# A change to a kernel

A Trainium2 kernel in Tile. Each change is traced through the code before it is run; then its result is given, and at the end why.

## The inputs

From the reference program:

~~~python
D_MODEL = 1024
BATCH = 1
SEQ = 256
DEPTH = 2
HEAD_DIM = 64
N_HEADS = 4
BRANCH_WIDTH = N_HEADS * HEAD_DIM
N_BRANCHES = 4
Q_BLOCK = 128
RMS_EPS = 1e-6
DSW_PATTERNS = ((128, 1), (512, 4), (2048, 16))
MLA_Q_RANK = 192
MLA_KV_RANK = 128
MLA_NOPE_DIM = 64
MLA_ROPE_DIM = 32
MLA_V_DIM = 64
ROPE_THETA = 10000.0
NSA_CMP_BLOCK = 32
NSA_CMP_STRIDE = 16
NSA_CMP_HIDDEN = 128
NSA_SEL_BLOCK = 64
NSA_TOP_N = 16
NSA_WINDOW = 512
NSA_KV_DIM = 64
NSA_FORCE_SCORE = 1e9
N_ALIBI_HEADS = 8
D_IN = sum(w for _, w in IN_SPLITS)
N_MIXERS = 2
N_ATTN_LAYERS = (DEPTH + 1) // 2
N_RWKV_LAYERS = DEPTH // 2
DA_HEADS = 8
DA_HEAD_DIM = D_MODEL // (2 * DA_HEADS)
DA_QBLOCK = 128
RMS_EPS_2 = 1e-5
RW_HEAD = 64
RW_HEADS = D_MODEL // RW_HEAD
RW_DECAY_LORA = max(32, int(round(1.8 * D_MODEL ** 0.5 / 32)) * 32)
RW_AAA_LORA = max(32, int(round(1.8 * D_MODEL ** 0.5 / 32)) * 32)
RW_MV_LORA = max(32, int(round(1.3 * D_MODEL ** 0.5 / 32)) * 32)
RW_GN_EPS = 64e-5
MOE_GROUPS = 4
def setup_inputs(seed=0):
    out = dict(first_inputs(seed))
    for name, value in second_inputs(seed + 1).items():
        if name != "x":
            out[name + "_2"] = value
    return out
def setup_inputs(seed=0):
    import zlib
    import numpy as np
    out = dict(_drawn_inputs(seed))
    spreads = {}
    factors = {'mla_q_norm': 7.563,
     'mla_kv_norm': 4.418,
     'nsa_b1': 8.0,
     'nsa_b2': 6.786,
     'b_merge': 8.0,
     'attn_subln_g_2': 6.259,
     'rw_w1_2': 8.0,
     'rw_w2_2': 8.0,
     'rw_a0_2': 5.66,
     'rw_k_k_2': 8.0,
     'rw_k_a_2': 7.034,
     'rw_lnx_g_2': 22.492,
     'rw_lnx_b_2': 24.318,
     'moe_rg_b_2': 8.0,
     'moe_re_b_2': 8.0}
    for name, (base, spread) in spreads.items():
        noise = np.random.default_rng([zlib.crc32(name.encode()), seed]).standard_normal(out[name].shape)
        drawn = base * np.exp(spread * noise) if base else spread * noise
        out[name] = __import__('jax').numpy.asarray(drawn.astype(out[name].dtype))
    for name, factor in factors.items():
        out[name] = (out[name] * factor).astype(out[name].dtype)
    return out
~~~

## The kernel

This version passes the check below. Parts that the changes do not touch are left out, as marked.

~~~python
import math
from contextlib import ExitStack
import numpy as np
import concourse.bass as bass
import concourse.tile as tile
from concourse import mybir
F32 = mybir.dt.float32
F32R = mybir.dt.float32r
I32 = mybir.dt.int32
AF = mybir.ActivationFunctionType
OP = mybir.AluOpType
AX = mybir.AxisListType
# ... lines 13 to 39 left out
def _block1_layer(inp, l):
# ... lines 41 to 46 left out
    cat = lambda *n: np.concatenate([cols[i] if isinstance(i, str) else i for i in n], axis=1)
# ... lines 48 to 50 left out
    small = np.concatenate([
        wuq[:128], np.concatenate([wuq[128:], z(64, 384)]), ukv,
        np.concatenate([inp["nsa_w2"][l, i] for i in (0, 0, 1, 1)], axis=1),
        z(128, 512)], axis=1)
# ... lines 55 to 63 left out
    for i in range(4):
        ch[f"br{i}"] = _kn(inp["w_branch"][l, i]).reshape(128, 2048)
# ... lines 66 to 76 left out
    vec[:64, V1["qn"] + 1] = qn[128:]
    put("kvn", inp["mla_kv_norm"][l][:, None])
    put("b1", np.ascontiguousarray(inp["nsa_b1"][l].T))
    b2 = inp["nsa_b2"][l]
# ... lines 81 to 87 stand in the diff
DBG = None
def _tables():
    t = np.arange(S)
    slopes = (2.0 ** (-8.0 * (np.arange(8) + 1) / 8)).astype(np.float32)
    p = np.arange(128)[:, None]
    d = p + 128 - np.arange(256)[None, :]
    blocks, off = [], 0
    def add(name, a):
        nonlocal off
        a = np.ascontiguousarray(a, np.float32).reshape(128, -1)
        C1[name] = (off, a.shape[1])
        blocks.append(a)
        off += a.shape[1]
    add("ident", np.eye(128))
# ... lines 102 to 110 left out
    cb = np.full((128, 4, 2, 32), NEG)
    for h in range(4):
        for tt in range(2):
            for n in range(15):
                dist = tt * 128 + np.arange(128) - (n * 16 + 31)
                cb[:, h, tt, n] = np.where(dist >= 0, slopes[1::2][h] * dist, NEG)
    add("cmp", cb)
    inv = (10000.0 ** (-np.arange(16, dtype=np.float32) / np.float32(16))).astype(np.float32)
    ang = t.astype(np.float32)[:, None] * inv[None]
    c, s = np.cos(ang), np.sin(ang)
    rc = np.concatenate([c, c], axis=1).reshape(2, 128, 32).transpose(1, 0, 2)
    rs = np.concatenate([-s, s], axis=1).reshape(2, 128, 32).transpose(1, 0, 2)
# ... lines 123 to 127 left out
    return np.concatenate(blocks, axis=1)
# ... lines 129 to 131 left out
def _rwkv_layer(inp):
# ... lines 133 to 144 left out
    vec = np.concatenate([_col(g(n).reshape(-1)) for n in ("mu", "w0", "a0", "k_k", "k_a", "r_k")], axis=1)
    return [ch[n] for n in NAMES_R], vec
C3 = {}
def _tables3():
    blocks, off = [], 0
    def add(name, a):
        nonlocal off
        a = np.ascontiguousarray(a, np.float32).reshape(128, -1)
        C3[name] = (off, a.shape[1])
        blocks.append(a)
        off += a.shape[1]
    s, t = np.arange(128)[:, None] % 64, np.arange(64)[None, :]
    strict, incl = (s < t) * 1.0, (s <= t) * 1.0
    add("gm0", np.concatenate([strict, incl], axis=1))
    add("gm1", np.concatenate([incl, strict], axis=1))
# ... lines 160 to 166 left out
    add("restart", np.broadcast_to((np.arange(256) % 64 != 0)[None], (128, 256)))
    add("head", np.arange(128)[:, None] // 64 == np.arange(2)[None])
# ... lines 169 to 172 left out
    return np.concatenate(blocks, axis=1)
def _attn_layer(inp):
    w = inp["attn_w_qkv_2"][0]
    wo = inp["attn_w_o_2"][0]
    un = lambda w, j: _kn(w[:, 256 * j:256 * j + 256]).reshape(128, 2048)
    ws = {"q": w[:, :D], "k": w[:, D:2 * D], "v": w[:, 2 * D:], "wo": wo}
    ch = {f"{n}{i}": un(a, i) for n, a in ws.items() for i in range(4)}
# ... lines 180 to 188 stand in the diff
    blocks, off = [], 0
    def add(name, a):
        nonlocal off
        a = np.ascontiguousarray(a, np.float32).reshape(128, -1)
        C2[name] = (off, a.shape[1])
        blocks.append(a)
        off += a.shape[1]
    p, c = np.arange(128)[:, None], np.arange(128)[None, :]
    add("before", p < c)
    add("slot", np.broadcast_to(c - SHIFT, (128, 128)))
    add("i32", np.broadcast_to(np.arange(32)[None], (128, 32)))
    add("pe", np.broadcast_to(p, (128, 32)))
# ... lines 201 to 214 stand in the diff
    out = {}
    wd, v1 = [], []
    for l in range(2):
        ch, vec = _block1_layer(inp, l)
        wd += ch
        v1.append(vec)
# ... lines 221 to 227 left out
    rows = {"fng": inp["final_norm_g"]}
    for l in range(2):
        for n in ("ln1_g", "ln1_b", "ln2_g", "ln2_b"):
            rows[f"{n}{l}"] = inp[n + "_2"][l]
    rows["lnx_g"], rows["lnx_b"] = inp["rw_lnx_g_2"][0], inp["rw_lnx_b_2"][0]
    out["rows"] = np.stack([rows[n] for n in ROWS])
# ... lines 234 to 237 left out
    for l in range(2):
        rw.append(_kn(np.concatenate([inp["moe_rg_w_2"][l], inp["moe_re_w_2"][l]], axis=1)).reshape(128, 288))
# ... lines 240 to 243 left out
    out["rw"] = np.concatenate(rw + [b], axis=1)
# ... lines 245 to 250 left out
    out["tab"] = _tables()
    out["vec1"] = np.concatenate(v1, axis=1)
    out["wd"] = np.stack(wd)
    return out
class K:
    def __init__(self, ctx, tc, A):
        self.tc, self.nc, self.A = tc, tc.nc, A
# ... lines 258 to 260 left out
        self.ring = pool("ring", NR_A)
        self.res = pool("res", 1)
        self.ps = None
        nt = A["tab"].shape[1]
# ... lines 265 to 267 left out
    def dbg(self, name, ap):
        if DBG is None:
            return
        shape = list(ap.shape)
        d = self.nc.dram_tensor("dbg_" + name, shape, F32, kind="ExternalOutput").ap()
        DBG.append("dbg_" + name)
        self.nc.sync.dma_start(d, ap)
    def tab(self, name):
        o, n = C1[name]
        return self.tabt[:, o:o + n]
    def pst(self, shape, dtype, name, tag, bufs=None):
        tag = self.pstags.get(tag, tag)
        return self.ps.tile(shape, dtype, name=name, tag=tag, bufs=self.psbufs[tag])
    def use_psum(self, pool, bufs, tags={}):
        self.ps, self.psbufs, self.pstags = pool, bufs, tags
    def mm_ps(self, name="mm"):
# ... lines 284 to 290 stand in the diff
    def layer_norm(self, pool, u, g, b, x):
        nc = self.nc
        st = pool.tile([128, 2, 2, 6], F32, name="lnst", tag="lnst")
# ... lines 294 to 299 left out
        for t in range(2):
            nc.vector.tensor_scalar(u[:, t, :], u[:, t, :], mv[:, t, 0:1], r[:, t:t + 1], op0=OP.subtract, op1=OP.mult)
            nc.vector.tensor_mul(u[:, t, :], u[:, t, :], g)
            nc.vector.tensor_add(x[:, t, :], u[:, t, :], b)
    def load(self, i):
        w = self.ring.tile([128, 2048], F32, name="w", tag="w")
        self.nc.sync.dma_start(w, self.A["wd"][i])
        return w
    def split(self, pool, src, n, tag, bufs, shape=None):
# ... lines 309 to 312 left out
        nc.scalar.copy(v(hi), src)
        nc.vector.tensor_sub(v(lo), src, v(hi.bitcast(F32)))
# ... lines 315 to 317 left out
    def units(self, seq):
        names, order, made = [n for n, _ in seq], [], {}
        start = {}
        def reach(p):
            while len(order) <= p and len(start) < len(names):
                n, mk = seq[len(start)]
                start[n] = len(order)
                order.extend(mk())
        def part(p):
# ... lines 327 to 342 left out
        (sh, sl), (mh, ml) = st, mv
        nc.tensor.matmul(out, sh, mh, start=start, stop=False, skip_group_check=True)
        nc.tensor.matmul(out, sh, ml, start=False, stop=False, skip_group_check=True)
# ... lines 346 to 375 left out
    def split_T(self, pool, src, g, name, bufs=1):
# ... lines 377 to 379 left out
        ident = self.ident
# ... lines 381 to 415 left out
def transpose_p(k, pool, p, bufs=2):
    nc = k.nc
    ps = k.pst([128, 512], F32, name="ptp", tag="t")
# ... lines 419 to 434 left out
def block1_layer(k, P, l, x):
    nc, tc = k.nc, k.tc
    if True:
        vec = k.vec1[:, NV1 * l:NV1 * l + NV1]
        v = lambda name, n, o=0: vec[:, V1[name] + o:V1[name] + o + n]
        tb = k.tab
# ... lines 441 to 462 left out
        seq = []
# ... lines 464 to 469 left out
        def fm_unit(c, name, scale=None):
# ... lines 471 to 516 left out
        ys = {}
# ... lines 518 to 526 left out
        def gate(i):
# ... lines 528 to 534 left out
            yh = P.tile([128, 2, 256], F32R, name=f"yh{i}", tag="yh", bufs=3)
            yl = P.tile([128, 2, 256], F32R, name=f"yl{i}", tag="yl", bufs=3)
# ... lines 537 to 562 left out
        for h in range(4):
            j, b = h // 2, 64 * (h % 2)
            sp = scores(k, aq[b:b + 64, j, :], ak[b:b + 64, j, :])
            p, _ = softmax_unit(k, P, sp, tb(f"a{h}"), None)
# ... lines 567 to 604 left out
        for h2 in range(2):
            tp = k.pst([128, 2, 256], F32, name="tp", tag="t")
# ... lines 607 to 622 left out
        for h in range(4):
            j, b = h // 2, 64 * (h % 2)
            sp = scores(k, bq[j][0:96, h % 2, :], bk[j][0:96, h % 2, :])
            p, _ = softmax_unit(k, P, sp, tb("causal"), None)
# ... lines 627 to 635 left out
        for w in range(2):
            src = kcp[64 * w:64 * w + 64, 1, :]
# ... lines 638 to 641 left out
        pos = v("pos", 64).rearrange("p (i j s) -> p i j s", i=2, s=2)
        for i in range(2):
            ir = slice(64 * i, 64 * i + 64)
            src = kcp[ir, 0, :].rearrange("p (n j s) -> p j n s", n=16, s=2)
# ... lines 646 to 661 left out
        nc.scalar.activation(U3, U3, AF.Tanh, scale=math.sqrt(2.0 / math.pi))
# ... lines 663 to 714 left out
        for h in range(4):
            j, b = h // 2, 64 * (h % 2)
            for w in range(2):
# ... lines 718 to 721 left out
                p, _ = softmax_unit(k, P, sp, tb(f"c{h}"), gt)
# ... lines 723 to 735 left out
        for h2 in range(2):
# ... lines 737 to 747 left out
            for h in (2 * h2, 2 * h2 + 1):
# ... lines 749 to 756 left out
                nc.tensor.matmul(zp[:, 128:256], tb("nones"), e[:, 256:384], start=False, stop=True,
                                 skip_group_check=True)
                nc.tensor.matmul(zp[:, 256:384], tb("tri"), e[:, 256:384], start=False, stop=True,
                                 skip_group_check=True)
# ... lines 761 to 792 left out
def attn_layer(k, P, x):
# ... lines 794 to 816 left out
    for i in range(4):
        ps = k.mm_ps()
        k.fm(ps, unit(f"q{i}"), xT)
        q = P.tile([128, 2, 256], F32, name="q", tag="fm", bufs=6)
        nc.scalar.activation(q, ps, AF.Copy, scale=-0.125)
        ps = k.mm_ps()
# ... lines 823 to 825 left out
        if i % 2 == 0:
            for h in range(2):
# ... lines 828 to 830 left out
                nc.scalar.copy(v, ps)
                vs[i + h] = v
        v = vs[i]
        for j in range(2):
            h = 2 * i + j
            pm = []
            for c in range(2):
# ... lines 838 to 840 left out
                if c == 1:
                    gt = nlam.to_broadcast([128, 2])
                pm.append(softmax_unit(k, P, sp, causal, gt, norm=(c == 0)))
            (p0, _), (p1, r1) = pm
            for s_, (a, b) in enumerate(((0, 256), (256, 384))):
# ... lines 846 to 857 left out
    for t in range(2):
        o3 = os_[:, t, :].rearrange("p (h e) -> p h e", h=8)
        nc.vector.tensor_mul(o3, o3, r[:, t, :, None].to_broadcast([128, 8, 128]))
    oT = k.split_T(P, os_, sub, "xT")
    g, b = k.row(P, "ln1_g0"), k.row(P, "ln1_b0")
    u = P.tile([128, 2, D], F32, name="u", tag="os")
    for u4 in range(4):
        ps = k.mm_ps()
        k.tm(ps, unit(f"wo{u4}"), oT)
# ... lines 867 to 888 stand in the diff
        self.nload = 0
        self.w = {}
    def unit(self, src):
        k, i = self.k, self.nload % (NR_A + NR_B + NR_C)
        self.nload += 1
        pool, tag, n = (k.ring, "w", NR_A) if i < NR_A else (k.ring2, "w2", NR_B) if i < NR_A + NR_B else (self.P, "w3", NR_C)
        w = pool.tile([128, 2048], F32, name="w", tag=tag, bufs=n)
        k.nc.sync.dma_start(w, src)
        return w
    def load(self, r, e):
        we = self.k.A["we"]
# ... lines 900 to 903 left out
    def tab(self, name):
        o, n = C2[name]
        return self.t2[:, o:o + n]
    def route(self):
        k, P, x, nc = self.k, self.P, self.x, self.k.nc
        tb = self.tab
# ... lines 910 to 916 stand in the diff
            ps = k.mm_ps()
            for j in range(2):
                kk = 2 * k2 + j
# ... lines 920 to 925 stand in the diff
        for kk in range(8):
            nc.tensor.matmul(lp[0:36], rw3[:, kk, :], xT[:, kk, :], start=(kk == 0), stop=(kk == 7))
        lT = P.tile([128, 256], F32, name="lT")
        nc.vector.tensor_scalar(lT[0:36], lp[0:36], rb, None, op0=OP.add)
        ltp = k.pst([128, 2, 36], F32, name="ltp", tag="mm")
        for t in range(2):
            nc.tensor.transpose(ltp[:, t, :], lT[0:36, 128 * t:128 * t + 128], k.ident[0:36, 0:36])
        nc.scalar.copy(lg, ltp)
        V = nc.vector
        sm = lambda name, *sh: P.tile([128, *sh], F32, name=name)
        bc = lambda a, n: a[:, :, None].to_broadcast([128, 2, n])
        wb = lambda name, n: tb(name)[:, None, :].to_broadcast([128, 2, n])
        def first(dst, e, mx, n, wname, tmp, tmx):
            V.tensor_tensor(tmp, e, bc(mx, n), op=OP.is_equal)
            V.tensor_mul(tmp, tmp, wb(wname, n))
            V.tensor_reduce(tmx, tmp, axis=AX.X, op=OP.max)
            V.tensor_tensor(dst, tmp, bc(tmx, n), op=OP.is_equal)
        st = sm("st", 12, 2)
        e4, t4, oh4 = sm("e4", 2, 4), sm("t4", 2, 4), sm("oh4", 2, 4)
        gl = lg[:, :, 0:4]
        V.tensor_reduce(st[:, 0], gl, axis=AX.X, op=OP.max)
        V.tensor_sub(e4, gl, bc(st[:, 0], 4))
        nc.scalar.activation(e4, e4, AF.Exp)
        V.tensor_reduce(st[:, 1], e4, axis=AX.X, op=OP.add)
        V.tensor_reduce(st[:, 2], e4, axis=AX.X, op=OP.max)
        first(oh4, e4, st[:, 2], 4, "w4", t4, st[:, 3])
        V.reciprocal(st[:, 1], st[:, 1])
        V.tensor_mul(st[:, 1], st[:, 1], st[:, 2])
        e32 = sm("e32", 2, 4, 8)
        e8, t8, oa, ob = sm("e8", 2, 8), sm("t8", 2, 8), sm("oa", 2, 8), sm("ob", 2, 8)
        for t in range(2):
            V.tensor_mul(e32[:, t], lg[:, t, 4:36].rearrange("p (g e) -> p g e", g=4),
                         oh4[:, t, :, None].to_broadcast([128, 4, 8]))
            V.tensor_reduce(e8[:, t], e32[:, t].rearrange("p g e -> p e g"), axis=AX.X, op=OP.add)
        V.tensor_reduce(st[:, 4], e8, axis=AX.X, op=OP.max)
        V.tensor_sub(e8, e8, bc(st[:, 4], 8))
        nc.scalar.activation(e8, e8, AF.Exp)
        V.tensor_reduce(st[:, 5], e8, axis=AX.X, op=OP.max)
        first(oa, e8, st[:, 5], 8, "w8", t8, st[:, 6])
        V.scalar_tensor_tensor(e8, oa, -2.0, e8, op0=OP.mult, op1=OP.add)
        V.tensor_reduce(st[:, 7], e8, axis=AX.X, op=OP.max)
        first(ob, e8, st[:, 7], 8, "w8", t8, st[:, 6])
# ... lines 968 to 972 left out
        m8 = sm("m8", 2, 8)
# ... lines 974 to 977 left out
        M, G = sm("M", 2, 4, 8), sm("G", 2, 4, 8)
        for t in range(2):
            o_ = oh4[:, t, :, None].to_broadcast([128, 4, 8])
            V.tensor_mul(M[:, t], o_, m8[:, t, None, :].to_broadcast([128, 4, 8]))
            V.tensor_mul(G[:, t], o_, oa[:, t, None, :].to_broadcast([128, 4, 8]))
        fl = lambda a, t: a[:, t].rearrange("p g e -> p (g e)")
        pp = k.pst([128, 4, 32], F32, name="pp", tag="mm")
        nc.tensor.matmul(pp[:, 0, :], tb("before"), fl(M, 0), start=True, stop=True)
        nc.tensor.matmul(pp[:, 1, :], ones, fl(M, 0), start=True, stop=False)
        nc.tensor.matmul(pp[:, 1, :], tb("before"), fl(M, 1), start=False, stop=True)
        for t in range(2):
            nc.tensor.matmul(pp[:, 2, :], ones, fl(M, t), start=(t == 0), stop=(t == 1))
        for t in range(2):
            nc.tensor.matmul(pp[0:32, 3, 0:1], fl(M, t), ones[:, 0:1], start=(t == 0), stop=(t == 1))
        self.posm = sm("posm", 2, 32)
        for t in range(2):
            V.scalar_tensor_tensor(self.posm[:, t], fl(M, t), -SHIFT, pp[:, t, :], op0=OP.mult, op1=OP.add)
        self.cnt = sm("cnt", 33)
        V.tensor_copy(self.cnt[:, 0:32], pp[:, 2, :])
        V.tensor_copy(self.cnt[0:32, 32:33], pp[0:32, 3, 0:1])
# ... lines 998 to 1027 stand in the diff
            nc.tensor.matmul(op[:, 1 + t, :], self.pgT[0:32, 0, 128 * t:128 * t + 128], pm, start=True, stop=True)
            nc.tensor.matmul(op[:, 3 + t, :], self.pgT[0:32, 1, 128 * t:128 * t + 128], pm, start=True, stop=True)
        oi = P.tile([32, 32], I32, name="oi" + n)
# ... lines 1031 to 1067 stand in the diff
                f = slice(128 * (2 * k2 + j), 128 * (2 * k2 + j) + 128)
                for t in range(2):
                    mv = oh[:, t, 0:w]
# ... lines 1071 to 1078 stand in the diff
        W = 512 // n
        ps = [k.pst([128, 512], F32, name="gu", tag="mm") for _ in range(2 if n == 1 else 1)]
        for kk in range(8):
            wk = w[kk // 2][:, 1024 * (kk % 2):1024 * (kk % 2) + 1024].rearrange("p (u n) -> p u n", u=2)
            st, sp = kk == 0, kk == 7
            if n == 1:
                for u in range(2):
                    nc.tensor.matmul(ps[u], xg[:, kk, :], wk[:, u, :], start=st, stop=sp)
            else:
                for g in range(n):
                    nc.tensor.matmul(ps[0][C * g:C * g + C, 0:2 * W].rearrange("p (u n) -> p u n", u=2), xg[:, kk, :],
                                     wk[:, :, W * g:W * g + W], start=st, stop=sp)
        hg, hu = (ps[0], ps[1]) if n == 1 else (ps[0][:, 0:W], ps[0][:, W:2 * W])
        a = P.tile([128, 512], F32, name="a", tag="a", bufs=2)[:, 0:W]
# ... lines 1093 to 1103 stand in the diff
            wk = w[4 + kk // 2][:, 1024 * (kk % 2):1024 * (kk % 2) + 1024]
            if n == 1:
                for u in range(2):
                    nc.tensor.matmul(yp[u], aT[:, 128 * kk:128 * kk + 128], wk[:, 512 * u:512 * u + 512], start=st, stop=sp)
            else:
                g0, b0 = divmod(kk, 4 // n)
                s_ = aT[:, 128 * b0 + C * g0:128 * b0 + C * g0 + C]
# ... lines 1111 to 1212 stand in the diff
                c = slice(512 * h, 512 * h + 512)
                nc.vector.scalar_tensor_tensor(u[:, t, c], x[:, t, c], ALPHA, self.acc[t][h], op0=OP.mult, op1=OP.add)
        k.layer_norm(P, u, g, b, x)
def rwkv_layer(k, P, x):
    nc = k.nc
    V, T, ACT, G = nc.vector, nc.tensor, nc.scalar, nc.gpsimd
    t3 = P.tile([128, k.A["tab3"].shape[1]], F32, name="t3")
    ACT.dma_start(t3, k.A["tab3"])
    def tb(name):
        o, n = C3[name]
        return t3[:, o:o + n]
# ... lines 1224 to 1230 left out
    for k2 in range(4):
        ps = k.mm_ps()
        for j in range(2):
            kk = 2 * k2 + j
            for t in range(2):
                T.transpose(ps[:, j, 128 * t:128 * t + 128], x[:, t, 128 * kk:128 * kk + 128], k.ident)
        (V.tensor_copy if k2 % 2 else ACT.copy)(xT[k2 // 2][:, 2 * (k2 % 2):2 * (k2 % 2) + 2, :], ps)
    xx = P.tile([128, 8, 256], F32, name="xx", tag="xx")
    for h in range(2):
        q = slice(4 * h, 4 * h + 4)
        V.tensor_scalar(xx[:, q, 0:1], xT[h][:, :, 0:1], -1.0, None, op0=OP.mult)
        (V if h else G).tensor_sub(xx[:, q, 1:256], xT[h][:, :, 0:255], xT[h][:, :, 1:256])
# ... lines 1243 to 1251 left out
            m = P.tile([128, 256], F32, name="mx", tag="mx", bufs=2)
# ... lines 1253 to 1273 left out
    xg = mix(5, "hTh")
# ... lines 1275 to 1289 left out
        ps = k.mm_ps()
# ... lines 1291 to 1298 left out
        ps = k.mm_ps()
# ... lines 1300 to 1309 left out
    def tile(j):
        K = kTs[j // 2][:, j % 2, :]
# ... lines 1312 to 1323 left out
        ACT.activation(lw_, wp, AF.Tanh, scale=0.5, bias=hw0[:, j:j + 1])
        V.tensor_scalar(lw_, lw_, c0, c0, op0=OP.mult, op1=OP.add)
        av = Tt("av", [128, 256])
        ACT.activation(av, ap, AF.Tanh, scale=0.5, bias=hw0[:, 8 + j:9 + j])
# ... lines 1328 to 1337 left out
        V.tensor_scalar(av, av, 0.5, 0.5, op0=OP.mult, op1=OP.add)
# ... lines 1339 to 1342 left out
        ACT.activation(di, cl, AF.Exp, scale=-1.0)
# ... lines 1344 to 1352 left out
        V.scalar_tensor_tensor(kp, kp, 1.0, K, op0=OP.add, op1=OP.mult)
# ... lines 1354 to 1374 left out
        tp = k.pst([128, 512], F32, name="tpa", tag="g")
# ... lines 1376 to 1381 left out
        tp = k.pst([128, 512], F32, name="tpb", tag="g")
# ... lines 1383 to 1420 left out
        for m in (2, 4, 8, 16, 32):
            last = m == 32
# ... lines 1423 to 1490 left out
    def finish(u4):
# ... lines 1492 to 1495 left out
        tmp = Tt("gtmp", [128, 2, 4, 64])
# ... lines 1497 to 1533 left out
            m = P.tile([128, 256], F32, name="mx", tag="mx", bufs=2)
# ... lines 1535 to 1542 left out
        ps = k.mm_ps()
# ... lines 1544 to 1556 left out
    oT = None
    for _ in ks(0):
        pass
    live, done, started, fins = [], set(), 0, 0
    kgen, knext, age = None, 1, 99
    while len(done) < 8 or live or fins < 4:
        age += 1
        nt = sum(1 for g in live if g[0] == "t")
        if started < 8 and nt < NLIVE and age >= STAG and started // 2 in kTs:
            live.append(("t", started, tile(started)))
            started, age = started + 1, 0
# ... lines 1568 to 1570 left out
        if oT is None and knext == 4 and kgen is None:
            oT = [P.tile([128, 8, 256], F32R, name="oT" + i, tag="hT" + i) for i in "hl"]
# ... lines 1573 to 1586 left out
        ps = k.mm_ps()
# ... lines 1588 to 1595 left out
def program(tc, A, out, start="l0", stop="out"):
    with ExitStack() as ctx:
# ... lines 1598 to 1607 left out
        k.ident = idn
# ... lines 1609 to 1613 left out
        k.vec2 = k.cst.tile([128, A["vec2"].shape[1]], F32, name="vec2")
        nc.scalar.dma_start(k.vec2, A["vec2"])
        with tc.tile_pool(name="psA", bufs=1, space=PSUM) as ps:
            k.use_psum(ps, PS_A)
            if "l0" in run or "l1" in run:
                with tc.tile_pool(name="b1c", bufs=1) as c1, tc.tile_pool(name="b1", bufs=1) as P:
                    k.tabt = c1.tile([128, A["tab"].shape[1]], F32, name="tab")
                    nc.sync.dma_start(k.tabt, A["tab"])
                    k.vec1 = c1.tile([128, 2 * NV1], F32, name="vec1")
                    nc.sync.dma_start(k.vec1, A["vec1"])
# ... lines 1624 to 1632 left out
        for l in range(2):
            if l == 1 and "rwkv" in run:
                with tc.tile_pool(name="psR", bufs=1, space=PSUM) as ps, tc.tile_pool(name="rwkv", bufs=1) as P:
                    k.use_psum(ps, PS_R, {"t": "mm"})
                    rwkv_layer(k, P, x)
            if f"moe{l}" in run:
                with tc.tile_pool(name=f"psM{l}", bufs=1, space=PSUM) as ps, \
                        tc.tile_pool(name=f"ring2{l}", bufs=1) as k.ring2, tc.tile_pool(name=f"moe{l}", bufs=1) as P:
                    k.use_psum(ps, PS_M, {"t": "mm"})
                    Moe(k, P, l, x).run()
        nc.sync.dma_start(out, x)
def kernel(**inputs):
    import concourse.bacc as bacc
    from concourse.bass_utils import run_bass_kernel_spmd
    arrays = layout(inputs)
    nc = bacc.Bacc("TRN2", target_bir_lowering=False, num_devices=1)
# ... lines 1649 to 1655 stand in the diff
~~~

## The check

Each version is built for the chip and then run in the instruction-level simulator with its race detector on. The run must end, and the outputs must be finite and agree with the reference within bounds. A version can fail by a data race, a semaphore race, a deadlock, NaN or inf, wrong values, a read of memory that it has not written, or a refusal by the build. The simulator fills memory that was never written with NaN and refuses most reads of bytes that still belong to an earlier tile. Tile gives a tile its slot at its first write; tiles of one tag take their slots in the order in which the code first writes them, while other ready work may be reordered; a deadlock over slots is found when the kernel is built. The race detector takes semaphore waits and drains, with what follows from them, as order. Queue order serves between TensorE's matmuls and transposes, except in the row-tile case below; on another engine it does not order a compute instruction's write after an earlier compute instruction's read, whatever the distance. It also counts as data races, when nothing orders them, two engines on one PSUM bank and 32-partition quadrant, reads included; two matmuls from different row tiles of one tiling mode into one bank and quadrant; and two Pool instructions in which different Q7 cores both read or both write the same 16 partitions, the cores being counted from each operand's start partition. A wait on an engine's compute instruction covers its earlier compute instructions. Most reads of SBUF or PSUM bytes last written under another tensor's name are refused, padding included.

## Change 1, to the kernel above

~~~diff
--- before.py
+++ after.py
@@ -81,7 +81,7 @@
     put("b2", np.concatenate([b2, b2], axis=1).T)
     put("pos", np.tile(inp["nsa_pos"][l].transpose(2, 0, 1).reshape(64, 64), (2, 1)))
     return ch, vec
-NR_A, NR_B, NR_C = 6, 4, 4
+NR_A, NR_B, NR_C = 6, 4, 5
 WB = 3
 C1 = {}
 FMB = 7
@@ -180,9 +180,7 @@
     return [ch[n] for n in NAMES_A]
 NSTAT = 2
 NCH, NLIVE, STAG = 3, 3, 8
-DEFER = 2
-PAT = "BBQBMBQBMBQBMBBMQ"
-BATCHES = None
+NBIG = 3
 C2 = {}
 SHIFT = 1024.0
 def _tables2():
@@ -201,14 +199,12 @@
     bon = np.where(np.arange(32) < NSTAT, 1.0e5 - np.arange(32), 31.0 - np.arange(32))
     add("bonr", np.broadcast_to(bon[None], (128, 32)))
     add("bonc", np.tile(bon, 4)[:, None])
-    nat = 31.0 - np.arange(32)
-    add("natr", np.broadcast_to(nat[None], (128, 32)))
-    add("natc", np.tile(nat, 4)[:, None])
+    add("natc", np.tile(31.0 - np.arange(32), 4)[:, None])
+    cap = np.full(32, 64.0)
+    cap[NSTAT:NSTAT + NBIG] = 128.0
+    add("cap", np.broadcast_to(cap[None], (128, 32)))
     add("w4", np.broadcast_to(4.0 - np.arange(4)[None], (128, 4)))
     add("w8", np.broadcast_to(8.0 - np.arange(8)[None], (128, 8)))
-    add("m1", np.ones((128, 1)))
-    add("m2", p // 64 == np.arange(2)[None])
-    add("m4", p // 32 == np.arange(4)[None])
     return np.concatenate(blocks, axis=1)
 def layout(inp):
     inp = {k: np.asarray(v) for k, v in inp.items()}
@@ -284,7 +280,7 @@
         return self.pst([128, 2, 256], F32, name=name, tag="mm")
     def row(self, pool, name, tag="row", c=slice(0, D)):
         n = c.stop - c.start
-        t = pool.tile([128, n], F32, name="row", tag=tag, bufs={"u": 1, "y": 3}.get(tag[0], 2))
+        t = pool.tile([128, n], F32, name="row", tag=tag, bufs={"u": 1}.get(tag[0], 2))
         i = ROWS.index(name)
         self.nc.scalar.dma_start(t, self.A["rows"][i:i + 1, c].to_broadcast([128, n]))
         return t
@@ -867,22 +863,16 @@
         c = slice(256 * u4, 256 * u4 + 256)
         nc.vector.scalar_tensor_tensor(u[:, :, c], x[:, :, c], ALPHA, ps, op0=OP.mult, op1=OP.add)
     k.layer_norm(P, u, g, b, x)
-def plan_batches():
-    n = 32 - NSTAT
-    cap = [128] * NSTAT + [128 if 512 // r > 64 else 64 if 512 // r > 32 else 32 for r in range(1, n + 1)]
-    big = [[r] for r in range(32) if cap[r] == 128]
-    mid = [r for r in range(32) if cap[r] == 64]
-    sml = [r for r in range(32) if cap[r] == 32]
-    mid = [mid[i:i + 2] for i in range(0, len(mid), 2)]
-    sml = [sml[i:i + 4] for i in range(0, len(sml), 4)]
-    seq = []
-    for c in PAT:
-        src, C = {"B": (big, 128), "M": (mid, 64), "Q": (sml, 32)}[c]
-        if src:
-            seq.append((C, src.pop(0)))
-    for src, C in ((big, 128), (mid, 64), (sml, 32)):
-        seq += [(C, g) for g in src]
-    return seq
+def plan():
+    big = list(range(NSTAT, NSTAT + NBIG))
+    mid = list(range(NSTAT + NBIG, 32))
+    groups = [[(r, 64) for r in range(NSTAT)]]
+    while big or mid:
+        if big and len(groups) % 2:
+            groups.append([(mid.pop(0), 64), (mid.pop(0), 64), (big.pop(0), 128)])
+        else:
+            groups.append([(mid.pop(0), 64) for _ in range(min(4, len(mid)))])
+    return groups
 class Moe:
     def __init__(self, k, P, l, x):
         self.k, self.P, self.l, self.x = k, P, l, x
@@ -910,7 +900,7 @@
         self.t2 = k.t2
         rw = k.rw[:, 288 * self.l:288 * self.l + 288]
         rb = k.rw[0:36, 576 + self.l:577 + self.l]
-        ones = P.tile([128, 128], F32, name="ones")
+        ones = self.ones = P.tile([128, 128], F32, name="ones")
         nc.gpsimd.memset(ones, 1.0)
         xT = P.tile([128, 8, 256], F32, name="xT", tag="xg", bufs=2)
         for k2 in range(4):
@@ -920,6 +910,9 @@
                 for t in range(2):
                     nc.tensor.transpose(ps[:, j, 128 * t:128 * t + 128], x[:, t, 128 * kk:128 * kk + 128], k.ident)
             (nc.vector.tensor_copy if k2 % 2 else nc.scalar.copy)(xT[:, 2 * k2:2 * k2 + 2, :], ps)
+        for t in range(2):
+            nc.scalar.copy(self.xh[:, t], x[:, t])
+            nc.gpsimd.tensor_sub(self.xl[:, t], x[:, t], self.xh[:, t].bitcast(F32))
         lg = P.tile([128, 2, 36], F32, name="lg")
         lp = k.pst([128, 256], F32, name="lp", tag="mm")
         rw3 = rw.rearrange("p (k n) -> p k n", k=8)
@@ -998,30 +991,27 @@
         self.Gf = G.rearrange("p t g e -> p t (g e)")
     def route2(self):
         k, P, nc = self.k, self.P, self.k.nc
-        V = nc.vector
-        sm = lambda name, *sh: P.tile([128, *sh], F32, name=name)
-        mx = sm("mxc", 1)
-        V.tensor_reduce(mx, self.cnt[:, 0:32], axis=AX.X, op=OP.max)
-        self.mxi = P.tile([128, 1], I32, name="mxi")
-        V.tensor_copy(self.mxi, mx)
+        V, tb = nc.vector, self.tab
         ptp = k.pst([128, 2, 256], F32, name="ptp", tag="mm")
         for t in range(2):
             nc.tensor.transpose(ptp[0:32, 0, 128 * t:128 * t + 128], self.posm[:, t], k.ident)
             nc.tensor.transpose(ptp[0:32, 1, 128 * t:128 * t + 128], self.Gf[:, t], k.ident)
+        q = P.tile([32, 2, 32], F32, name="rkt")
+        c = P.tile([32, 1], F32, name="rkc")
+        V.scalar_tensor_tensor(q[:, 0], self.cnt[0:32, 0:32], 32.0, tb("bonr")[0:32], op0=OP.mult, op1=OP.add)
+        V.scalar_tensor_tensor(c, self.cnt[0:32, 32:33], 32.0, tb("bonc")[0:32], op0=OP.mult, op1=OP.add)
         self.pgT = P.tile([128, 2, 256], F32, name="pgT")
         V.tensor_copy(self.pgT[0:32], ptp[0:32])
-        self.posR, self.GR, self.ordi = self.rank("bonr", "bonc", "s")
-    def rank(self, br, bcn, n):
+        self.pm = P.tile([32, 32], F32, name="pm")
+        R, self.ordi = self.rank(q[:, 0], c, q[:, 1], self.pm, "s")
+        self.posR, self.GR = R[:, 0:2], R[:, 2:4]
+    def rank(self, row, col, tmp, pm, n):
         k, P, nc = self.k, self.P, self.k.nc
         V, tb = nc.vector, self.tab
-        q = P.tile([32, 5, 32], F32, name="rkt" + n)
-        c = P.tile([32, 2], F32, name="rkc" + n)
-        V.scalar_tensor_tensor(q[:, 0], self.cnt[0:32, 0:32], 32.0, tb(br)[0:32], op0=OP.mult, op1=OP.add)
-        V.scalar_tensor_tensor(c[:, 0:1], self.cnt[0:32, 32:33], 32.0, tb(bcn)[0:32], op0=OP.mult, op1=OP.add)
-        V.tensor_scalar(q[:, 1], q[:, 0], c[:, 0:1], None, op0=OP.is_gt)
-        V.tensor_reduce(c[:, 1:2], q[:, 1], axis=AX.X, op=OP.add)
-        V.tensor_scalar(q[:, 2], tb("i32")[0:32], c[:, 1:2], None, op0=OP.is_equal)
-        pm = q[:, 2]
+        c = P.tile([32, 1], F32, name="rko" + n)
+        V.tensor_scalar(tmp, row, col, None, op0=OP.is_gt)
+        V.tensor_reduce(c, tmp, axis=AX.X, op=OP.add)
+        V.tensor_scalar(pm, tb("i32")[0:32], c, None, op0=OP.is_equal)
         op = k.pst([128, 6, 32], F32, name="op", tag="mm")
         nc.tensor.matmul(op[0:32, 0, :], tb("pe")[0:32], pm, start=True, stop=True)
         for t in range(2):
@@ -1031,37 +1021,38 @@
         V.tensor_copy(oi, op[0:32, 0, :])
         R = P.tile([128, 4, 32], F32, name="pR" + n)
         V.tensor_copy(R, op[:, 1:5, :])
-        return R[:, 0:2], R[:, 2:4], oi
-    def onehot(self, C, ranks, posR, dst):
+        return R, oi
+    def excess(self):
         k, P, nc = self.k, self.P, self.k.nc
-        n, r0 = len(ranks), ranks[0]
-        V = nc.vector
-        for t in range(2):
-            for q in range(n):
-                V.tensor_scalar(dst[:, t, C * q:C * q + C], self.tab("slot")[:, 0:C], posR[:, t, r0 + q:r0 + q + 1],
-                                None, op0=OP.is_equal)
-            if n * C < 128:
-                V.memset(dst[:, t, n * C:128].bitcast(F32), 0.0)
-    def slots(self, C, ranks, GR, dst):
+        V, tb = nc.vector, self.tab
+        t = P.tile([32, 32], F32, name="ext")
+        self.exc = P.tile([32, 2], F32, name="exc")
+        V.tensor_mul(t, self.pm, tb("cap")[0:32])
+        V.tensor_reduce(self.exc[:, 1:2], t, axis=AX.X, op=OP.add)
+        V.tensor_sub(self.exc[:, 0:1], self.cnt[0:32, 32:33], self.exc[:, 1:2])
+        V.tensor_scalar(self.exc[:, 0:1], self.exc[:, 0:1], 0.0, None, op0=OP.max)
+        ps = k.pst([128, 32], F32, name="exs", tag="mm")
+        nc.tensor.matmul(ps[:, 0:1], self.ones[0:32], self.exc[:, 0:1], start=True, stop=True)
+        self.mxi = P.tile([128, 1], I32, name="mxi")
+        V.tensor_copy(self.mxi, ps[:, 0:1])
+    def onehot(self, C, pos, dst):
+        for t in range(2):
+            self.k.nc.vector.tensor_scalar(dst[:, t], self.tab("slot")[:, 0:C], pos[:, t], None, op0=OP.is_equal)
+    def slots(self, C, oh, G):
         k, P, nc = self.k, self.P, self.k.nc
-        n, r0 = len(ranks), ranks[0]
-        V = nc.vector
-        ps = k.pst([128, 2, 256], F32, name="oT", tag="mm")
-        for t in range(2):
-            nc.tensor.transpose(ps[:, 0, 128 * t:128 * t + 128], dst[:, t].bitcast(F32), k.ident)
-        nq = 128 // C
-        for t in range(2):
-            nc.tensor.matmul(ps[:, 1, 0:n], dst[:, t].bitcast(F32), GR[:, t, r0:r0 + n], start=(t == 0), stop=(t == 1))
+        ps = k.pst([128, 512], F32, name="oT", tag="mm")
+        for t in range(2):
+            o = oh[:, t].bitcast(F32)
+            o = o[:, None, :].to_broadcast([128, 2, C]) if C == 64 else o
+            nc.tensor.matmul(ps[:, 128 * t:128 * t + 128], o, k.ident, start=True, stop=True, skip_group_check=True)
+            nc.tensor.matmul(ps[:, 256:257], o, G[:, t], start=(t == 0), stop=(t == 1), skip_group_check=True)
         oT = P.tile([128, 256], F32R, name="ohT", tag="ohT", bufs=3)
-        nc.scalar.copy(oT, ps[:, 0, :])
-        gs = P.tile([128, 8], F32, name="gs", tag="gs", bufs=3)
-        V.tensor_mul(gs[:, 1:1 + n], ps[:, 1, 0:n], self.tab(f"m{nq}")[:, 0:n])
-        V.tensor_reduce(gs[:, 0:1], gs[:, 1:1 + n], axis=AX.X, op=OP.add)
-        return oT, gs[:, 0:1]
-    def gather(self, oh, nb):
+        nc.scalar.copy(oT, ps[:, 0:256])
+        gs = P.tile([128, 1], F32, name="gs", tag="gs", bufs=3)
+        nc.vector.tensor_copy(gs, ps[:, 256:257])
+        return oT, gs
+    def gather(self, xg, oh, w):
         k, P, nc = self.k, self.P, self.k.nc
-        xg = P.tile([128, 8, 256], F32, name="xg", tag="xg", bufs=2)
-        w = 128 * nb
         for k2 in range(4):
             ps = k.mm_ps()
             for j in range(2):
@@ -1071,8 +1062,10 @@
                     nc.tensor.matmul(ps[:, j, 0:w], self.xh[:, t, f], mv, start=(t == 0), stop=False)
                     nc.tensor.matmul(ps[:, j, 0:w], self.xl[:, t, f], mv, start=False, stop=(t == 1))
             (nc.vector.tensor_copy if k2 % 2 else nc.scalar.copy)(xg[:, 2 * k2:2 * k2 + 2, 0:w], ps[:, :, 0:w])
-        return xg
-    def expert(self, C, xg, w, yb, q):
+            yield
+    def xg_tile(self):
+        return self.P.tile([128, 8, 256], F32, name="xg", tag="xg", bufs=2)
+    def expert(self, C, xg, w, fill):
         k, P, nc = self.k, self.P, self.k.nc
         V = nc.vector
         n = 128 // C
@@ -1093,11 +1086,13 @@
         nc.scalar.activation(a, hg, AF.Tanh, scale=0.5)
         V.scalar_tensor_tensor(a, a, 1.0, hg, op0=OP.add, op1=OP.mult)
         V.scalar_tensor_tensor(a, a, 0.5, hu, op0=OP.mult, op1=OP.mult)
+        fill(0)
         tp = k.pst([128, 512], F32, name="aTp", tag="mm")
         for b in range(4 // n):
             nc.tensor.transpose(tp[:, 128 * b:128 * b + 128], a[:, 128 * b:128 * b + 128], k.ident)
         aT = P.tile([128, 512], F32, name="aT", tag="aT", bufs=2)
-        (nc.scalar.copy if n == 1 else V.tensor_copy)(aT[:, 0:W], tp[:, 0:W])
+        nc.scalar.copy(aT[:, 0:W], tp[:, 0:W])
+        fill(1)
         yp = [k.pst([128, 512], F32, name="yp", tag="mm") for _ in range(2 if n == 1 else 1)]
         for kk in range(4):
             st, sp = kk == 0, kk == 3
@@ -1111,102 +1106,118 @@
                 for g in range(n):
                     nc.tensor.matmul(yp[0][C * g:C * g + C, 0:2 * W], s_, wk[:, 2 * W * g:2 * W * g + 2 * W],
                                      start=st, stop=sp)
-        if n == 1:
-            return yp
-        ye = P.tile([128, 512], F32, name="ye", tag="ye", bufs=2)
-        nc.scalar.copy(ye[:, 0:2 * W], yp[0][:, 0:2 * W])
-        for g in range(n):
-            nc.scalar.dma_start(yb[C * q:C * q + C, 2 * W * g:2 * W * g + 2 * W], ye[C * g:C * g + C, 0:2 * W])
-    def combine(self, oT, gs, y, first, last):
+        return yp
+    def scaled(self, y, gs):
         k, P, nc = self.k, self.P, self.k.nc
-        yh = P.tile([128, 1024], F32R, name="yh", tag="yh", bufs=1)
-        yl = P.tile([128, 1024], F32R, name="yl", tag="yl", bufs=1)
+        out = []
+        for p in y:
+            yh = P.tile([128, 512], F32R, name="yh", tag="yh", bufs=2)
+            yl = P.tile([128, 512], F32R, name="yl", tag="yl", bufs=2)
+            nc.scalar.activation(yh, p, AF.Copy, scale=gs)
+            nc.vector.scalar_tensor_tensor(yl, p, gs, yh.bitcast(F32), op0=OP.mult, op1=OP.subtract)
+            out.append((yh, yl))
+        return out
+    def combine(self, oT, ys, first, last):
+        nc = self.k.nc
         for u in range(2):
-            c = slice(512 * u, 512 * u + 512)
-            nc.scalar.activation(yh[:, c], y[u], AF.Copy, scale=gs)
-            nc.vector.scalar_tensor_tensor(yl[:, c], y[u], gs, yh[:, c].bitcast(F32), op0=OP.mult, op1=OP.subtract)
+            (yh, yl), r = (ys[u], slice(0, 128)) if len(ys) == 2 else (ys[0], slice(64 * u, 64 * u + 64))
             for t in range(2):
                 o = self.acc[t][u]
-                tt = oT[:, 128 * t:128 * t + 128]
-                nc.tensor.matmul(o, tt, yh[:, c], start=first, stop=False, skip_group_check=True)
-                nc.tensor.matmul(o, tt, yl[:, c], start=False, stop=last, skip_group_check=True)
+                tt = oT[r, 128 * t:128 * t + 128]
+                nc.tensor.matmul(o, tt, yh[r], start=first, stop=False, skip_group_check=True)
+                nc.tensor.matmul(o, tt, yl[r], start=False, stop=last, skip_group_check=True)
     def overflow(self):
         k, P, nc = self.k, self.P, self.k.nc
-        posR, GR, oi = self.rank("natr", "natc", "o")
-        nc.vector.tensor_scalar(posR, posR, -128.0, None, op0=OP.add)
-        for r in range(3):
+        V, tb = nc.vector, self.tab
+        key, row = (P.tile([32, n], F32, name="ov" + str(n)) for n in (1, 64))
+        V.scalar_tensor_tensor(key, self.exc[:, 0:1], 32.0, tb("natc")[0:32], op0=OP.mult, op1=OP.add)
+        ps = k.pst([128, 32], F32, name="ovr", tag="mm")
+        nc.tensor.matmul(ps[0:32], key.to_broadcast([32, 32]), k.ident[0:32, 0:32], start=True, stop=True)
+        V.tensor_copy(row[:, 0:32], ps[0:32])
+        pm = P.tile([32, 32], F32, name="ovp")
+        R, oi = self.rank(row[:, 0:32], key, row[:, 32:64], pm, "o")
+        cp = k.pst([128, 32], F32, name="ovc", tag="mm")
+        nc.tensor.matmul(cp, self.exc[:, 1:2].to_broadcast([32, 128]), pm, start=True, stop=True)
+        pos = P.tile([128, 2, 32], F32, name="ovs")
+        V.tensor_sub(pos, R[:, 0:2], cp[:, None, :].to_broadcast([128, 2, 32]))
+        for r in range(7):
             e = nc.values_load(oi[0:1, r:r + 1], engines=[mybir.EngineType.SP], min_val=0, max_val=31,
                                skip_runtime_bounds_check_because="an order of 32 experts holds 0 to 31")
             self.load("o", e)
-            oh = P.tile([128, 2, 256], F32R, name="oh", tag="oh", bufs=2)
-            self.onehot(128, [r], posR, oh[:, :, 0:128])
-            oT, gs = self.slots(128, [r], GR, oh[:, :, 0:128])
-            xg = self.gather(oh, 1)
-            y = self.expert(128, xg[:, :, 0:128], self.w["o"], None, 0)
-            self.combine(oT, gs, y, False, True)
+            for part in range(2 if r < 2 else 1):
+                if part:
+                    V.tensor_scalar(pos[:, :, r], pos[:, :, r], -128.0, None, op0=OP.add)
+                oh = P.tile([128, 2, 256], F32R, name="oh", tag="oh", bufs=2)[:, :, 0:128]
+                self.onehot(128, pos[:, :, r:r + 1], oh)
+                oT, gs = self.slots(128, oh, R[:, 2:4, r:r + 1])
+                xg = self.xg_tile()
+                for _ in self.gather(xg, oh, 128):
+                    pass
+                y = self.expert(128, xg[:, :, 0:128], self.w["o"], lambda i: None)
+                self.combine(oT, self.scaled(y, gs), False, True)
     def run(self):
         k, P, x, nc, l = self.k, self.P, self.x, self.k.nc, self.l
-        A = k.A
         for r in range(NSTAT):
             self.load(r, r)
         self.xh = P.tile([128, 2, D], F32R, name="xh")
         self.xl = P.tile([128, 2, D], F32R, name="xl")
-        for t in range(2):
-            nc.scalar.copy(self.xh[:, t], x[:, t])
-            nc.vector.tensor_sub(self.xl[:, t], x[:, t], self.xh[:, t].bitcast(F32))
         self.route()
         self.acc = [[k.pst([128, 512], F32, name=f"acc{t}{u}", tag=f"acc{t}{u}") for u in range(2)] for t in range(2)]
-        seq = plan_batches()
-        metas, xgs = {}, {}
+        groups = plan()
+        got = {}
         def prep(i):
-            grp = seq[i:i + 2]
-            if not grp:
-                return
             oh = P.tile([128, 2, 256], F32R, name="oh", tag="oh", bufs=2)
-            for b, (C, ranks) in enumerate(grp):
-                pos = self.posm if ranks[-1] < NSTAT else self.posR
-                self.onehot(C, ranks, pos, oh[:, :, 128 * b:128 * b + 128])
-            xg = self.gather(oh, len(grp))
-            for b, (C, ranks) in enumerate(grp):
-                g = self.Gf if ranks[-1] < NSTAT else self.GR
-                metas[i + b] = self.slots(C, ranks, g, oh[:, :, 128 * b:128 * b + 128])
-            for b in range(len(grp)):
-                xgs[i + b] = xg[:, :, 128 * b:128 * b + 128]
-        pend = []
-        def flush(age):
-            while pend and pend[0][0] <= age:
-                pend.pop(0)[1]()
+            xg = self.xg_tile()
+            w = 0
+            for r, C in groups[i]:
+                pos = self.posm if r < NSTAT else self.posR
+                self.onehot(C, pos[:, :, r:r + 1], oh[:, :, w:w + C])
+                got[r] = (oh[:, :, w:w + C], xg[:, :, w:w + C])
+                w += C
+            yield from self.gather(xg, oh, w)
+        for _ in prep(0):
+            pass
         self.route2()
-        prep(0)
-        done = 0
-        for i, (C, ranks) in enumerate(seq):
-            yb = None
-            if C < 128:
-                yb = P.tile([128, 1024], F32, name="yb", tag="yb", bufs=3)
-                if len(ranks) * C < 128:
-                    nc.gpsimd.memset(yb[len(ranks) * C:128], 0.0)
-            for q, r in enumerate(ranks):
+        seq = [(i, r, C) for i, g in enumerate(groups) for r, C in g]
+        metas, pend = {}, []
+        def meta(n):
+            if n < len(seq) and seq[n][1] in got:
+                r = seq[n][1]
+                metas[n] = self.slots(seq[n][2], got[r][0], (self.Gf if r < NSTAT else self.GR)[:, :, r:r + 1])
+        meta(0)
+        nxt = iter(())
+        with k.tc.manual_schedule(engines={mybir.EngineType.PE}):
+            for n, (i, r, C) in enumerate(seq):
                 if r >= NSTAT:
                     e = nc.values_load(self.ordi[0:1, r:r + 1], engines=[mybir.EngineType.SP], min_val=0, max_val=31,
                                        skip_runtime_bounds_check_because="an order of 32 experts holds 0 to 31")
                     self.load(r, e)
-                y = self.expert(C, xgs[i][:, :, C * q:C * q + C], self.w[r], yb, q)
-                done += 1
-                flush(done - DEFER)
-                if q == 0 and i % 2 == 1:
-                    prep(i + 1)
-            oT, gs = metas[i]
-            if C < 128:
-                y = [yb[:, 0:512], yb[:, 512:1024]]
-                pend.append((done, lambda oT=oT, gs=gs, y=y, i=i: self.combine(oT, gs, y, i == 0, i == len(seq) - 1)))
-            else:
-                self.combine(oT, gs, y, i == 0, i == len(seq) - 1)
-        flush(done)
-        mxv = nc.values_load(self.mxi[0:1, 0:1], min_val=0, max_val=256,
-                             skip_runtime_bounds_check_because="an expert has 0 to 256 tokens")
-        with k.tc.If(mxv > 128):
+                first, last = r == groups[i][0][0], r == groups[i][-1][0]
+                if first and i + 1 < len(groups):
+                    nxt = prep(i + 1)
+                def fill(j):
+                    if j == 0:
+                        while pend:
+                            pend.pop(0)()
+                        for _ in range(1 if len(groups[i]) == 4 else 2):
+                            next(nxt, None)
+                        if n == 4:
+                            self.excess()
+                    else:
+                        if last:
+                            for _ in nxt:
+                                pass
+                        meta(n + 1)
+                y = self.expert(C, got[r][1], self.w[r], fill)
+                oT, gs = metas[n]
+                ys = self.scaled(y, gs)
+                pend.append(lambda oT=oT, ys=ys, n=n: self.combine(oT, ys, n == 0, n == len(seq) - 1))
+            pend.pop()()
+        mxv = nc.values_load(self.mxi[0:1, 0:1], min_val=0, max_val=512,
+                             skip_runtime_bounds_check_because="there are 512 assignments")
+        with k.tc.If(mxv > 0):
             self.overflow()
-        g, b = k.row(P, f"ln2_g{l}", tag="yb"), k.row(P, f"ln2_b{l}", tag="yb")
+        g, b = k.row(P, f"ln2_g{l}", tag="yr"), k.row(P, f"ln2_b{l}", tag="yr")
         u = P.tile([128, 2, D], F32, name="u", tag="xg", bufs=2)
         for t in range(2):
             for h in range(2):
@@ -1649,7 +1660,7 @@
     aps = {n: nc.dram_tensor("in_" + n, a.shape, mybir.dt.from_np(a.dtype), kind="ExternalInput").ap()
            for n, a in arrays.items()}
     out = nc.dram_tensor("out", (S, D), F32, kind="ExternalOutput").ap()
-    with tile.TileContext(nc) as tc:
+    with tile.TileContext(nc, schedule_with_timeline_sim=True) as tc:
         program(tc, aps, out.rearrange("(t p) d -> p t d", t=2))
     r = run_bass_kernel_spmd(nc, [{"in_" + n: a for n, a in arrays.items()}], core_ids=[0])
     return r.results[0]["out"].reshape(1, S, D)
~~~

### Trace

1. Hunks in order.
 - `NR_C` 4 to 5: tag "w3" gets one more 8 KiB slot.
 - `DEFER`/`PAT` go and `NBIG = 3` arrives.
 - Table 2 gains "cap"; it loses "natr" and "m1/m2/m4".
 - `row` loses the "y" bufs entry.
 - `plan_batches` becomes `plan`.
 - `ones` is kept on self. xh/xl are written inside `route`, xl by Pool.
 - `route2`/`rank` take row and column operands; `excess` is new.
 - `onehot` handles one rank. `slots` becomes matmuls into a [128,512] "mm" bank.
 - `gather` becomes a generator, and `expert` gets `fill`.
 - `scaled`/`combine` replace the `yb` buffer.
 - `overflow` covers 7 ranks. `run` uses `manual_schedule` for PE. TileContext gets a timeline option.

2. Groups. `plan` starts with [(0,64),(1,64)]; mid is ranks 5..31, 27 of them. Groups 1, 3 and 5 take two mid and one big; groups 2, 4 and 6 take four. That uses 2+4+2+4+2+4 = 18, leaving 9, so 4, 4 and 1. All 32 ranks appear. Widths are 128, then 256, and 64 for the last group, so `xg` and `oh` of width 256 hold each one.

3. `oh` and `xg`, bufs=2. Tag "xg" is first xT, then group 0, then group 1 in xT's slot after the routing matmuls. Group 2's first write falls at group 1's first `fill(0)`, after group 0's experts and metas were issued. For the last rank of group i, `fill(1)` drains `nxt` and then calls `meta(n + 1)`, so `got` holds the next group's first rank. At n=0, `next(nxt, None)` has already filled `got` for group 1. No missing key on any trip.

4. ohT and gs (bufs=3) and yh/yl (bufs=2). At n the pending combine of n-1 is popped in `fill(0)`, before `scaled` of n writes. A big rank takes two yh tiles, both read by its own combine before the next `scaled`. No circular claim shows. The "mm" bufs come from `PS_M`, which is left out. The gu tiles are read by the tanh chain before `fill(0)` takes another, and yp is released by `scaled`.

5. 64-slot output layout. With n=2, W=256, expert g writes `yp[0][64*g:64*g+64, 0:512]` with wk columns 512g on. So rows 0:64 hold columns 0..511 and rows 64:128 hold 512..1023. `combine` uses `slice(64 * u, 64 * u + 64)` on both oT and yh, which matches provided oT and gs are duplicated over the halves. `o[:, None, :].to_broadcast([128, 2, C])` does duplicate them. Row tile 0 goes only to acc[t][0] and row tile 64 only to acc[t][1], so no two row tiles of that mode share a bank.

6. The new `slots`, by hand. `ps` is one [128,512] F32 tile, 2048 bytes, exactly one bank. PE receives:
 - t=0: `ps[:, 0:128]`, start=True.
 - t=0: `ps[:, 256:257]`, start=True, stop=False. Partial gates from token tile 0.
 - t=1: `ps[:, 128:256]`, start=True.
 - t=1: `ps[:, 256:257]`, start=False, stop=True.
 Does column 256 still add at the fourth matmul? The Trainium skill's PSUM page says a first_mm matmul clears the written bits of the whole 2 KiB bank over the quadrants it writes, data untouched. The third matmul writes all 128 partitions, four quadrants, so it clears column 256's bit. The fourth then finds a clear bit and overwrites.

7. Does something else save it? The old code issued both transposes first and then the two gate matmuls, with no start between the halves. Here the third sits inside the open group, and `skip_group_check=True` turns off the builder's complaint. All four are TensorE instructions on one bank; matmuls complete in program order, and inside `manual_schedule` PE keeps the written order. Columns 0:128 need no second add, so the transposed one-hots are right. Only the gate column loses its first half.

8. Effect. `gs` copies `ps[:, 256:257]`, which is sum over tokens 128..255 of oh*G. A slot whose token is among 0..127 has a zero one-hot column in tile 1, so its gate becomes 0. `nc.scalar.activation(yh, p, AF.Copy, scale=gs)` then gives zero, and yl = 0 - 0. The MoE contribution of every token 0..127 vanishes in every expert, in both layers. u then becomes ALPHA*x alone for those rows, and the layer norm turns that into finite but different rows. An unused slot already had gate 0, so no NaN arises.

9. Operands elsewhere. `key.to_broadcast([32, 32])` against ident yields key[n] in every row, as meant. `self.ones[0:32]` is written by the memset in `route`, and `exc` by `excess` at n=4, ahead of `pend.pop()()` and the mxi load. `pm` is written in `rank` before `excess` reads it. xl on Pool has SBUF operands only. `gs` as a [128,1] scale is legal. PSUM inputs: `V.tensor_sub(pos, R.., cp..)` has one, and the yl instruction has one, p.

10. `overflow`: `exc` is count minus capacity, clamped at 0, and ranks 0 and 1 get two parts with a -128 shift. It uses the same `slots` and would carry the same loss.

11. Space: "w3" adds 8 KiB; yb (12) and ye (4) go, and the ln2 rows under "yr" take 8. yh/yl stay at 8 KiB together. Net growth is small or none.

12. Weighing. `manual_schedule` and the timeline option rest on builder behaviour not printed, a small chance of refusal or deadlock. The gate column is certain on the printed order: the start of the third matmul ends the accumulation of the second, so half of the tokens lose their experts. The forecast is finite, wrong values.

Verdict before the run: it gives wrong values (chance of passing: 4 in 100).

### Result

The version was refused by the build.

~~~text
AssertionError: matmul: the stationary operand (lhsT) lowers to [[512, 128], [0, 2], [1, 64]], which must be a [K, M] pattern with exactly one free dimension (got 3 dims including the partition dim); slice or rearrange lhsT so its free dims merge (the compiler back end: "RHS AP can only have one free dimension")
  line 1653, in program: Moe(k, P, l, x).run()
  line 1187, in run: meta(0)
  line 1186, in meta: metas[n] = self.slots(seq[n][2], got[r][0], (self.Gf if r < NSTAT else self.GR)[:, :, r:r + 1])
  line 1047, in slots: nc.tensor.matmul(ps[:, 128 * t:128 * t + 128], o, k.ident, start=True, stop=True, skip_group_check=True)
~~~

## Trying a fix

The message names the transposing matmul in `slots`, reached from `meta(0)`. Its stationary operand lowers to 128 partitions with pitch 512, a step-0 dimension of 2 and a run of 64. That is the change's `o[:, None, :].to_broadcast([128, 2, C])`: step 0 followed by step 1 cannot merge, and one free dimension is allowed. Step 5 accepted this operand. The gate matmul uses it too. The other broadcasts, of `key` and `exc`, repeat one column and keep one free dimension. A repair must still copy the slots to both halves; writing each C-partition block with the plain one-hot does so, as `expert` already does for `yp`, without wider SBUF tiles. Step 6's gate loss is separate: both transposes must precede the gate pair.

~~~diff
--- before.py
+++ after.py
@@ -1043,8 +1043,9 @@
         ps = k.pst([128, 512], F32, name="oT", tag="mm")
         for t in range(2):
-            o = oh[:, t].bitcast(F32)
-            o = o[:, None, :].to_broadcast([128, 2, C]) if C == 64 else o
-            nc.tensor.matmul(ps[:, 128 * t:128 * t + 128], o, k.ident, start=True, stop=True, skip_group_check=True)
-            nc.tensor.matmul(ps[:, 256:257], o, G[:, t], start=(t == 0), stop=(t == 1), skip_group_check=True)
+            for h in range(0, 128, C):
+                nc.tensor.matmul(ps[h:h + C, 128 * t:128 * t + 128], oh[:, t].bitcast(F32), k.ident, start=True, stop=True)
+        for h in range(0, 128, C):
+            for t in range(2):
+                nc.tensor.matmul(ps[h:h + C, 256:257], oh[:, t].bitcast(F32), G[:, t], start=(t == 0), stop=(t == 1))
         oT = P.tile([128, 256], F32R, name="ohT", tag="ohT", bufs=3)
         nc.scalar.copy(oT, ps[:, 0:256])
~~~

Each stationary operand is now a plain [128, C] slice, and the 64-row outputs start at partition 0 or 64, covering whole quadrants. No start comes between a half's two gate matmuls, so both token tiles add. A 64-slot expert issues eight matmuls instead of four; tiles and space are unchanged. The refusal stopped the build early, so scheduling under `manual_schedule`, `PS_M` slots and the overflow block remain untested and are the main risk. Chance of passing: 77 in 100.

The patched version passed the check.

The run confirms that the build takes plain `[128, C]` stationary slices and that the outputs agree; nothing was run on a chip. The patch cures the refusal and keeps the layout, giving up the single duplicating matmul: a 64-wide rank issues four more. The reordering of the gate pair was not run alone, so that fault is unproven by run. The patch also drops `skip_group_check=True` in `slots`, which the try leaves unsaid. The try's demand that both transposes precede the gate pair is too strict: no start that writes a half's own rows of the bank may fall between its two gate matmuls, and the pair could also come first, since a later start clears bits and not data.

## Why change 1 failed

The rule that decides comes from the message: a stationary operand is [K, M] with one free dimension. For the repeat and the 64 columns to merge, the outer step would have to be 64; it is 0. Before the change `slots` passed the whole 128-column `dst[:, t]`, which has one free dimension, and it issued both transposes ahead of the gate matmuls, so neither fault could arise.

On a chip. The build refuses this version, so no program exists and nothing reaches a chip.

The trace in hindsight. Step 5 went wrong: it checked the values and rows of the duplicated view and never whether a matmul accepts it as stationary operand. Step 9, which covered operands, passed over it. The printed code showed a zero step before a run of 64, which cannot be one dimension.

Step 6 agrees with the Trainium skill's PSUM page, but a build refusal comes first, and no run tested change 1's order without the broadcast; the patched version does not have that order. Step 7 treated `skip_group_check=True` as silencing a builder complaint, which nothing printed shows. Step 12 forecast wrong values and looked for refusal only in `manual_schedule` and the timeline option, both of which the patched version keeps and passes with.

To carry over. When a change feeds a new view, whether broadcast, sliced or rearranged, to a matmul as lhsT, write out its step and count pairs and check that the free dimensions merge into one. A zero-step repeat in front of a run of columns does not merge.
